# A change to a kernel

A Trainium2 kernel in raw Bass. Each change is traced through the code before it is run; then its result is given, and at the end why.

## The inputs

From the reference program:

~~~python
D_MODEL = 1024
BATCH = 1
SEQ = 1024
DEPTH = 1
DEC_BATCH = 8
DEC_SEQ = 1
PAST_LEN = 1024
PAGE_SIZE = 128
HEAD_DIM = 64
NSA_HEADS = 8
CMP_BLOCK = 32
SEL_BLOCK = 64
TOP_N = 16
WINDOW = 512
DIFF_HEADS = 4
DIFF_KV_HEADS = 2
DIFF_GROUP = DIFF_HEADS // DIFF_KV_HEADS
DIFF_VDIM = 2 * HEAD_DIM
NSA_WIDTH = NSA_HEADS * HEAD_DIM
DIFF_WIDTH = DIFF_HEADS * DIFF_VDIM
D_FF = ((8 * D_MODEL + 3 * 256 - 1) // (3 * 256)) * 256
Q_BLOCK = 128
CACHE_SIZES = (HEAD_DIM, HEAD_DIM, HEAD_DIM, HEAD_DIM, DIFF_KV_HEADS * 2 * HEAD_DIM, DIFF_KV_HEADS * DIFF_VDIM)
CACHE_W = sum(CACHE_SIZES)
WIN_W = 2 * HEAD_DIM
IN_SIZES = (NSA_WIDTH, CACHE_W, WIN_W, 3 * NSA_HEADS, DIFF_HEADS * 2 * HEAD_DIM, 2 * D_MODEL)
IN_W = sum(IN_SIZES)
FORCE_SCORE = 1e9
NEG_INF = -1e30
EPS = 1e-6
kernel_name = 'nsa_diffattn_gated_merge_step'
~~~

The reference program's inputs, by name, type and shape:

~~~text
x_prompt: float32 [1, 1024, 1024]
x_sample: float32 [8, 1, 1024]
cache_kv: float32 [1, 80, 128, 768]
state_win_kv: float32 [1, 8, 512, 128]
page_table: int32 [8, 8]
c_prompt: float32 [1, 1024]
c_sample: float32 [8, 1024]
w_ada: float32 [1, 1024, 6144]
b_ada: float32 [1, 6144]
norm1_g: float32 [1, 1024]
norm2_g: float32 [1, 1024]
w_in: float32 [1, 1024, 3992]
nsa_q_norm: float32 [1, 64]
nsa_k_norm: float32 [1, 3, 64]
nsa_cmp_wk: float32 [1, 32]
nsa_cmp_wv: float32 [1, 32]
nsa_cmp_pe: float32 [1, 32, 64]
diff_q_norm: float32 [1, 64]
diff_k_norm: float32 [1, 64]
diff_lambda: float32 [1, 4, 64]
diff_subln: float32 [1, 128]
w_br_nsa: float32 [1, 512, 1024]
w_br_diff: float32 [1, 512, 1024]
w_out: float32 [1, 1024, 1024]
w_ffn_in: float32 [1, 1024, 5632]
w_ffn_out: float32 [1, 2816, 1024]
~~~

## The kernel

This version passes the check below. Parts that the changes do not touch are left out, as marked.

~~~python
from contextlib import ExitStack
import numpy as np
from collections import namedtuple
import concourse.bass as bass
from concourse import mybir
F32 = mybir.dt.float32
F32R = mybir.dt.float32r
I32 = mybir.dt.int32
ALU = mybir.AluOpType
ACT = mybir.ActivationFunctionType
AX = mybir.AxisListType
ds = bass.ds
P = 128
D = 1024
KD = D // P
SEQ = 1024
TT = SEQ // P
NDEC = 8
NTOK = SEQ + NDEC
NC9 = NDEC + 1
HD = 64
# ... lines 22 to 28 left out
EPS = 1e-6
NEG = -1e30
LAM_INIT = 0.8 - 0.6 * 1.0
C_QN, C_CK, C_CV, C_SK, C_SV, C_DK, C_DV, C_WK, C_WV, C_G, C_QD, C_M = np.cumsum(
# ... lines 33 to 35 left out
ZCH = 324
NZCH = ZW // ZCH
MC = 2 * D
TCH = NTOK // 3
# ... lines 40 to 42 left out
class Scope:
# ... lines 44 to 56 left out
    def sb(self, name, shape, dt=F32, side=None):
        return self.stack.enter_context(self.nc.sbuf_tensor(f"{self.tag}_{name}", shape, dt, side=side or self.side))
    def ps(self, name, shape, dt=F32):
        return self.stack.enter_context(self.nc.psum_tensor(f"{self.tag}_{name}", shape, dt))
    def sem(self, name):
        self.sems.append(self.nc.alloc_semaphore(f"{self.tag}_{name}"))
        return self.sems[-1]
    def pool_sem(self, name):
        return self.nc.alloc_semaphore(f"{self.tag}_{name}")
def f32(ap):
    return ap.bitcast(F32)
def modulation_and_h(nc, io, g):
    ZC = 486
    NZ = ZW // ZC
    with Scope(nc, "mod") as s:
# ... lines 72 to 89 left out
        silu_done, cT_ps, cT_done = s.sem("silu"), s.sem("cT_ps"), s.sem("cT_done")
# ... lines 91 to 100 left out
        with nc.Block() as block:
# ... lines 102 to 196 left out
            def _(dve):
# ... lines 198 to 206 left out
                for n in range(NMOD):
# ... lines 208 to 233 left out
                    if n == FIRST:
# ... lines 235 to 240 left out
                        dve.tensor_copy(g.hT_hi[:, :, SEQ:NTOK], hs[:]).then_inc(coef, 1)
                        dve.wait_ge(coef, 4)
                        dve.tensor_tensor(g.hT_lo[:, :, SEQ:NTOK], hs[:], f32(g.hT_hi[:, :, SEQ:NTOK]), ALU.subtract).then_inc(coef, 1)
                mod_evacuated(NMOD - 1)
                for n in range(NMOD, NMOD + NZ):
# ... lines 246 to 251 stand in the diff
    ORDER = Z_ORDER
    g.tsel = a.sb("tsel", [P, SEQ])
# ... lines 254 to 256 left out
    g.rs = a.sb("rs", [P, TT, NG])
    rs = g.rs
    with Scope(nc, "z") as s:
        raw, hi0, lo0 = g.zraw[:], g.zhi[:], g.zlo[:]
        whi = [hi0, s.sb("whi1", [P, KD, ZCH], F32R)[:]]
        wlo = [lo0, s.sb("wlo1", [P, KD, ZCH], F32R)[:]]
        sq = [s.sb(f"sq{i}", [P, 8 * HD]) for i in range(2)]
        iot = s.sb("iot", [P, SEQ], I32)
        acc = [s.ps(f"acc{i}", [P, 512]) for i in range(6)]
        w_in, raw_free, w_hi, w_lo = s.sem("w_in"), s.sem("raw_free"), s.sem("w_hi"), s.sem("w_lo")
        acc_full, z_done = s.sem("acc_full"), s.sem("z_done")
        sqd, ssd, means, roots, chain, rs_q, gat = (s.sem(x) for x in ("sqd", "ssd", "means", "roots", "chain", "rs_q", "gat"))
        iota, tabs, keeps, qp = s.sem("iota"), s.sem("tabs"), s.sem("keeps"), s.sem("qp")
        w = io["w_in"][0].rearrange("(k p) n -> p k n", p=P)
        closing = {1: ((C_QD, 8, 14),), 3: ((C_QN, NH, 0),), 5: ((C_SK, 1, 8), (C_DK, 4, 9), (C_WK, 1, 13))}
        units = [(n, t) for n in range(NM6) for t in range(TT)]
        turns = {u: i for i, u in enumerate((n, t) for n, t in units if n in closing)}
        with nc.Block() as block:
            @block.sync
            def _(sp):
                for n, c in enumerate(ORDER):
# ... lines 278 to 337 left out
            def _(dve):
                k = [0]
                def link(ins):
                    k[0] += 1
                    ins.then_inc(chain, 1)
                    dve.wait_ge(chain, k[0])
# ... lines 344 to 355 left out
                def sums(n, t):
# ... lines 357 to 362 left out
                    dve.tensor_scalar(part, part, 1.0 / HD, EPS, ALU.mult, ALU.add).then_inc(means, 1)
                def inverse(n):
                    o, m = closing[n][0][2], sum(x[1] for x in closing[n])
                    dve.wait_ge(roots, n // 2 + 1)
                    dve.reciprocal(rs[:, :, o:o + m], rs[:, :, o:o + m]).then_inc(rs_q, 1)
                def normalise_queries(t):
# ... lines 369 to 374 stand in the diff
                        if n in closing:
# ... lines 376 to 380 left out
                        if n == 4:
                            if t == 0:
                                dve.wait_ge(rs_q, 2)
# ... lines 384 to 390 stand in the diff
                        pe.wait_ge(w_lo, n)
                    if u >= 6:
                        pe.wait_ge(z_done, u - 5)
                    for k in range(KD):
                        for q, (x, b) in enumerate(((g.hT_hi, whi), (g.hT_lo, whi), (g.hT_hi, wlo))):
                            mm = pe.matmul(acc[u % 6][:, 0:ZCH], x[:, k, tok], b[j][:, k, :],
                                           start=(k == 0 and q == 0), stop=(k == KD - 1 and q == 2))
# ... lines 398 to 404 stand in the diff
    g.rows_out = s.sem("rows_out")
def prepare_keys(nc, io, g, a):
    g.kkd = a.sb("kkd", [P, 4 * SEQ], F32R)
    g.kk = [a.sb(f"kk{i}", [P, SEQ], F32R) for i in range(2)]
    g.kk += [g.kkd[:, i * SEQ:(i + 1) * SEQ] for i in range(4)]
    g.kkc = a.sb("kkc", [P, 32], F32R)
# ... lines 411 to 418 stand in the diff
        kcs = s.sb("kcs", [32, 1])
        kcd = s.sb("kcd", [32, 2, HD])
# ... lines 421 to 427 stand in the diff
                act.wait_ge(cs, 3)
                act.activation(kcsq[:], kc[:], ACT.Square, accum_out=kcs[:]).then_inc(gat, 1)
# ... lines 430 to 437 stand in the diff
                for v in range(2):
                    for t in range(TT):
                        rhs = ckp[:, t, :] if v == 0 else g.z[:, t, C_CV:C_SK]
# ... lines 441 to 494 stand in the diff
def attention_stream():
# ... lines 496 to 535 left out
def attention(nc, io, g):
    items, jobs = attention_stream()
    NU = 2 * TT
# ... lines 539 to 569 left out
    with Scope(nc, "nsa") as s:
# ... lines 571 to 590 left out
        cs = s.sb("cs", [P, TT])
# ... lines 592 to 609 left out
        with nc.Block() as block:
# ... lines 611 to 643 left out
            def _(pe):
# ... lines 645 to 665 left out
                def values(t):
                    jb = jobs[t]
                    if jb.b == 0 and jb.group >= 2:
                        before = owner[jb.group - 2]
# ... lines 670 to 809 left out
            def _(dve):
# ... lines 811 to 823 left out
                def shares_of_two(t):
                    jb = jobs[t]
                    f, i, at, gate = jb.at // 4, jobs[t].tile, jb.at % NU - 3, jb.head * 3 + 1
                    low, high = sorted((i, TT - 1 - i))
# ... lines 828 to 965 left out
def tail(nc, io, g):
    KB = NH * HD // P
    NU = 4 * KB + 1
    NF = D_FF // P
    NO = 3 * KD
    LASTP = SEQ - 2 * TCH
    with Scope(nc, "tail") as s:
        pair = lambda a: a.rearrange("p (i k n) -> p i k n", i=2, n=P)
        raw, whi, wlo = pair(g.br_raw[:]), pair(g.br_hi[:]), pair(g.br_lo[:])
        raw, whi, wlo = ([a[:, i] for i in range(2)] for a in (raw, whi, wlo))
# ... lines 976 to 992 left out
        a_hi = [g.wo57[:, 2 * i * NTOK:(2 * i + 1) * NTOK] for i in range(2)]
        a_lo = [g.wo57[:, (2 * i + 1) * NTOK:(2 * i + 2) * NTOK] for i in range(2)]
        sg = [g.act[:, i * TCH:(i + 1) * TCH] for i in range(2)]
        av = [g.act[:, (2 + i) * TCH:(3 + i) * TCH] for i in range(2)]
        y = [flat(r)[:, i * D:(i + 1) * D] for r in raw_u for i in range(2)]
        aT, hs, d8, total_s, ones = g.aT, g.hs, g.d8, g.total_s, g.ones
# ... lines 999 to 1004 stand in the diff
        pg, pv = [bank[:, i, :] for i in (2, 0)], [bank[:, i, :] for i in (3, 1)]
        po = [bank[:, 4 + i, :] for i in range(4)]
        w_in, gate_in = [s.sem(f"w_in{i}") for i in range(2)], [s.sem(f"gate_in{i}") for i in range(2)]
        oT_ps, oT_hi_done, oT_split = s.sem("oT_ps"), s.sem("oT_hi_done"), s.sem("oT_split")
        raw_free, w_hi, w_lo, w_free, gate_free = (s.sem(x) for x in ("raw_free", "w_hi", "w_lo", "w_free", "gate_free"))
        br_full, prod, merged, m_hi_done, m_split = (s.sem(x) for x in ("br_full", "prod", "merged", "m_hi_done", "m_split"))
# ... lines 1011 to 1013 left out
        sq_done, added, ss_ps, mean, root, rs = (s.sem(x) for x in ("sq_done", "added", "ss_ps", "mean", "root", "rs"))
        t_done, h_hi_done, h_ready, hs_st, coef = (s.sem(x) for x in ("t_done", "h_hi_done", "h_ready", "hs_st", "coef"))
# ... lines 1016 to 1018 left out
        gate_full, val_full, silu_done, a_done, a_hi_done, a_ready = (
            s.sem(x) for x in ("gate_full", "val_full", "silu_done", "a_done", "a_hi_done", "a_ready"))
# ... lines 1021 to 1030 left out
        cols = [C_QN + k * P for k in range(KB)] + [C_QD + k * P for k in range(KB)]
        tok = lambda c: slice(c * TCH, (c + 1) * TCH)
        rows = lambda t: P if t < TT else NDEC
# ... lines 1034 to 1045 stand in the diff
        with nc.Block() as block:
            @block.sync
            def _(sp):
                with sp.Fori(0, KD // 2) as i:
                    for j in range(2):
                        n = i * 2 + j
                        sp.wait_ge(raw_free, n + 1)
                        sp.dma_start(raw[j][:, 0:KB, :], w_a[:, :, ds(n * P, P)]).then_inc(w_in[j], 16)
                        sp.dma_start(raw[j][:, KB:2 * KB, :], w_b[:, :, ds(n * P, P)]).then_inc(w_in[j], 16)
# ... lines 1055 to 1108 left out
            def act_output(act):
# ... lines 1110 to 1135 left out
                def hi_h(c, k):
                    v = c * KD + k
                    act.wait_ge(t_done, v + 1)
                    act.activation(h_hi[:, k, c * TCH:c * TCH + part_w(c)], t_n[v % 2][:, 0:part_w(c)], ACT.Identity,
                                   bias=g.modT[:, 3 * KD + k, NDEC:NC9]).then_inc(h_hi_done, 1)
# ... lines 1141 to 1151 left out
                for u in range(KD - 3, KD):
                    square(u)
# ... lines 1154 to 1164 stand in the diff
                        hi_hidden(act, 1, 1)
# ... lines 1166 to 1194 stand in the diff
                    if t >= 4:
                        act.wait_ge(y_out[t % 4], t // 4 * 16)
                    act.activation(y[t % 4][0:rows(t), 0:512], pg[t % 2][0:rows(t), :], ACT.Copy).then_inc(y_sb[0], 1)
            @block.scalar
            def _(act):
                act_merge(act)
# ... lines 1201 to 1232 stand in the diff
                    pe.wait_ge(prod, 6 + BR_ALL - 1)
                else:
                    pe.wait_ge(mean, c)
                pe.matmul(b_ss, ones[:], part[c % 2], start=True, stop=True).then_inc(ss_ps, 1)
            def pe_output(pe):
                def x_transposed(v):
                    t, half = v // 2, v % 2
                    if v < 2:
                        pe.wait_ge(prod, 6 + BR_ALL - 2)
# ... lines 1242 to 1253 left out
                for u in range(3 * KD):
# ... lines 1255 to 1261 left out
                    elif u >= 4:
                        pe.wait_ge(comb, comb_at(u - 4))
                    for k in range(KD):
                        for q, (w, h) in enumerate(((wo_hi, h_hi), (wo_lo, h_hi), (wo_hi, h_lo))):
                            mm = pe.matmul(b_out[u % 4][:, 0:TCH], w[n][:, k, :], h[:, k, tok(c)],
                                           start=(k == 0 and q == 0), stop=(k == KD - 1 and q == 2))
                    mm.then_inc(out_full, 1)
                    if c == 0:
                        x_transposed(2 * n)
# ... lines 1271 to 1277 stand in the diff
                for c in range(3):
# ... lines 1279 to 1296 stand in the diff
                c = p // 2
                pe.wait_ge(a_ready, f * 3 + c + 1)
                for k in range(p % 2 * 4, p % 2 * 4 + 4):
                    u = c * KD + k
                    pe.wait_ge(o_read, f * NO + u + 1)
                    for q, (a, w) in enumerate(((a_hi, ohi), (a_hi, olo), (a_lo, ohi))):
                        mm = pe.matmul(po[u % 4][:, 0:TCH], w[j][:, k * P:(k + 1) * P], a[j][:, tok(c)], start=(q == 0), stop=(q == 2))
# ... lines 1304 to 1336 left out
            def dve_merge(dve):
                def lo_branch(n, j):
                    dve.wait_ge(w_hi, n + 1)
                    dve.tensor_tensor(wlo[j], raw[j], f32(whi[j]), ALU.subtract).then_inc(w_lo, 1)
                    dve.wait_ge(w_lo, n + 1)
                    dve.sem_inc(raw_free, 1)
                def gated_product(n, j, c, b):
                    dve.wait_ge(br_full, n * 6 + c * 2 + b + 1)
                    gt = gate[j][:, b, tok(c)]
                    dve.tensor_tensor(gt, b_br[c * 2 + b][:, 0:TCH], gt, ALU.mult).then_inc(prod, 1)
                def merge(n, j, round):
                    lo_branch(n + 1, 1 - j)
                    dve.wait_ge(gate_in[j], round * 16 + 16)
# ... lines 1350 to 1355 stand in the diff
                    dve.tensor_tensor(channel(m_lo, n), gate[j][:, 0, :], f32(channel(m_hi, n)), ALU.subtract).then_inc(m_split, 1)
                    dve.wait_ge(m_split, n + 1)
                    dve.sem_inc(gate_free, 1)
                def merge_last(n, j):
                    dve.wait_ge(gate_in[j], n // 2 * 16 + 16)
                    for c in range(3):
                        for b in range(2):
                            gated_product(n, j, c, b)
                        dve.wait_ge(prod, n * 6 + c * 2 + 8)
                        both, first, second = m_hi[:, n, tok(c)], gate[j][:, 0, tok(c)], gate[j][:, 1, tok(c)]
# ... lines 1366 to 1391 left out
            def lo_output_weights(dve, n):
                dve.wait_ge(wo_hi_done, n + 1)
                dve.tensor_tensor(wo_lo[n], wo_raw[n % 2], f32(wo_hi[n]), ALU.subtract).then_inc(wo_split, 1)
            def split_hidden(dve, f, j):
                dve.wait_ge(u_hi_done, f + 1)
# ... lines 1397 to 1402 stand in the diff
                    b = b_out[u % 4]
                    dve.wait_ge(out_full, u + 1)
                    if c == 2:
                        dve.tensor_tensor(d8[:, n, :], b[:, LASTP:TCH], g.modT[:, 2 * KD + n, 0:NDEC], ALU.mult).then_inc(d8_done, 1)
                    here = x2T[:, n, c * TCH:c * TCH + part_w(c)]
                    dve.scalar_tensor_tensor(out=here, in0=b[:, 0:part_w(c)], scalar=g.modT[:, 2 * KD + n, NDEC:NC9], in1=here,
                                             op0=ALU.mult, op1=ALU.add).then_inc(comb, 1)
                    if c == 2:
                        late = x2T[:, n, SEQ:NTOK]
# ... lines 1412 to 1427 left out
                def scaled(c, k):
                    v = c * KD + k
                    w = part_w(c)
                    if v >= 2:
                        dve.wait_ge(h_ready, v - 1)
                    dve.scalar_tensor_tensor(out=t_n[v % 2][:, 0:w], in0=x2T[:, k, c * TCH:c * TCH + w], scalar=aT[:, k, NDEC:NC9],
                                             in1=rstd[:, 0:w], op0=ALU.mult, op1=ALU.mult).then_inc(t_done, 1)
                def lo_h(c, k):
                    v = c * KD + k
                    here = slice(c * TCH, c * TCH + part_w(c))
# ... lines 1438 to 1443 stand in the diff
                                      ALU.mult).then_inc(hs_st, 1)
                    dve.wait_ge(hs_st, 1)
# ... lines 1446 to 1451 left out
                    dve.tensor_tensor(h_lo[:, :, late], hs[:], f32(h_hi[:, :, late]), ALU.subtract).then_inc(hs_st, 1)
# ... lines 1453 to 1463 left out
                dve.sem_inc(raw_u_free, 1)
# ... lines 1465 to 1468 left out
                dve.sem_inc(raw_u_free, 1)
                dve.sem_inc(a_done, 1)
                for u in range(KD, 3 * KD):
# ... lines 1472 to 1487 stand in the diff
                dve.wait_ge(comb, comb_at(3 * KD - 1))
                dve.sem_inc(a_done, 1)
# ... lines 1490 to 1500 stand in the diff
                def split_output(f, j):
                    dve.wait_ge(o_hi_done, f + 1)
                    dve.tensor_tensor(olo[j], raw_o[j], f32(ohi[j]), ALU.subtract).then_inc(o_ready, 1)
                    dve.wait_ge(o_ready, f + 1)
                    dve.sem_inc(raw_o_free, 1)
                def gated(f, j, before=None):
                    for c in range(3):
                        n = f * 3 + c
# ... lines 1509 to 1517 stand in the diff
                        dve.tensor_tensor(a_lo[j][:, tok(c)], av[b], f32(a_hi[j][:, tok(c)]), ALU.subtract).then_inc(a_ready, 1)
                        if before is not None:
                            accumulate(before, 2 * c + 1)
# ... lines 1521 to 1580 left out
def gates_and_decode(nc, io, g):
    NM = MC // P
    NP = NDEC // 2
    R = 16
    NW = WINDOW // P
    NY = 11
    NK = NPAGE + 1
    HALVES = NM * 3 * 2
# ... lines 1589 to 1591 left out
    with Scope(nc, "dec") as s:
        raw = [s.sb(f"raw{i}", [P, KD, P]) for i in range(2)]
        whi = [s.sb(f"whi{i}", [P, KD, P], F32R) for i in range(2)]
        wlo = [s.sb(f"wlo{i}", [P, KD, P], F32R) for i in range(2)]
# ... lines 1596 to 1621 left out
        rs = s.sb("rs", [P, 2, 6, NK])
        kc = s.sb("kc", [32, 2, HD])
# ... lines 1624 to 1632 left out
        low = s.sb("low", [R, 16])
# ... lines 1634 to 1639 left out
        ps = s.sb("ps", [P, 3, R])
# ... lines 1641 to 1643 left out
        qs = [early[:, b * 1024:(b + 1) * 1024].rearrange("p (h x d) -> p h x d", h=NH, x=2) for b in range(3)]
# ... lines 1645 to 1649 left out
        dsq = sqt[0:NDEC].rearrange("p a t c -> p (a t c)")[:, 0:ZW]
        od = early[:, 0:NH * 5 * HD].rearrange("p (h c) -> p h c", h=NH)
        zraw, zhi, zlo = g.zraw[:], g.zhi[:], g.zlo[:]
        osq = sqt[0:NDEC].rearrange("p a t c -> p (a t c)")[:, 0:512].rearrange("p (j v) -> p j v", j=NDH)
        gacc = [s.ps(f"gacc{i}", [P, 512]) for i in range(2)]
        kt = [s.ps(f"kt{i}", [P, 512]) for i in range(2)]
        sc = s.ps("sc", [P, 512])
        ma = s.ps("ma", [P, 512])
        oa = s.ps("oa", [P, 512])
        odf = s.ps("odf", [P, 512])
        w_in = [s.pool_sem(f"w_in{i}") for i in range(2)]
        raw_free, w_hi, w_lo = s.sem("raw_free"), s.sem("w_hi"), s.sem("w_lo")
        acc_full, acc_free = s.sem("acc_full"), s.sem("acc_free")
# ... lines 1663 to 1667 left out
        dsq_done, dsq_free, q_ready, k_ready, q_ps, kn_ps, q_done, gat = (
            s.sem(x) for x in ("dsq_done", "dsq_free", "q_ready", "k_ready", "q_ps", "kn_ps", "q_done", "gat"))
        sq_done, sum_done, sv_done, kc_ps, kc_done, kcT_ps, kcT_sb, kt_full, kt_sb, kt_used = (
            s.sem(x) for x in ("sq_done", "sum_done", "sv_done", "kc_ps", "kc_done", "kcT_ps", "kcT_sb", "kt_full", "kt_sb", "kt_used"))
        ks_done, means, roots = s.sem("ks_done"), s.sem("means"), s.sem("roots")
        sC_ps, sC_max, sC_exp, pC_done, imp_ps, pCT_ps, pCT_sb, low_done, mask_ps = (
            s.sem(x) for x in ("sC_ps", "sC_max", "sC_exp", "pC_done", "imp_ps", "pCT_ps", "pCT_sb", "low_done", "mask_ps"))
# ... lines 1675 to 1681 stand in the diff
        sel3 = lambda a, n: a.rearrange("p (t x h) -> p t x h", t=n, x=2)
        with nc.Block() as block:
            @block.sync
            def _(sp):
                sp.dma_start(ptab[:], io["page_table"].rearrange("b n -> (b n)").unsqueeze(0)).then_inc(pt_in, 16)
                sp.dma_start(tab[:], io["dec_tab"]).then_inc(t_in, 16)
                sp.dma_start(io["new_d"], g.zd[:, C_CK:C_G]).then_inc(row_d, 16)
                sp.dma_start(io["kv_s"][0, :, 0, :], g.zd[:, C_CK:C_WK]).then_inc(rows_out, 16)
# ... lines 1690 to 1875 left out
            def _(pe):
                def gate_half(H):
                    G, half = H // 2, H % 2
                    n, c = G // 3, G % 3
                    tok = slice(c * TCH, (c + 1) * TCH)
# ... lines 1881 to 2027 left out
                for H in range(HALVES):
                    gate_half(H)
                    prepare(H)
                    for p in range(NP):
# ... lines 2032 to 2037 stand in the diff
                def link(ins):
                    n[0] += 1
                    ins.then_inc(chain, 1)
                    dve.wait_ge(chain, n[0])
# ... lines 2042 to 2077 left out
                def new_queries():
# ... lines 2079 to 2091 left out
                    for o, c, k in ((0, C_SK, 1), (1, C_DK, 4), (5, C_WK, 1)):
                        ins = dve.tensor_tensor(kns[:, o:o + k, :], zrow(c, k), rt(8 + o, k), ALU.mult)
# ... lines 2094 to 2133 left out
                def compressed_keys(p):
                    dve.wait_ge(roots, 2 * p + 2)
                    link(dve.reciprocal(kcr[:], kcr[:]))
                    for x in range(2):
                        ins = dve.scalar_tensor_tensor(out=kc[:, x, :], in0=kc[:, x, :], scalar=kcr[:, x:x + 1], in1=g.gain[0:32, 1, :],
# ... lines 2139 to 2152 left out
                def block_choice(p):
# ... lines 2154 to 2163 left out
                    for half in range(2):
                        ins = dve.tensor_tensor(lowx[:, half], low[:, half:16:2].unsqueeze(2).broadcast_to([R, NPAGE, 2]),
                                                tab[:, T_FIRST:T_MAP].unsqueeze(1).broadcast_to([R, NPAGE, 2]), ALU.mult)
                    ins.then_inc(low_done, 1)
                def scaled_scores(p):
# ... lines 2169 to 2177 left out
                    for at, m, j in ((S_SEL, NK, 0), (S_WIN, NW + 1, 5)):
                        ins = dve.tensor_tensor(sel3(sco[:, at:at + m * R], m), sel3(sc[:, at:at + m * R], m),
# ... lines 2180 to 2194 left out
                def shift(p):
                    dve.wait_ge(mb_ps, p + 1)
                    for i, (at, m) in enumerate(((S_SEL, NK), (S_DIF, NK), (S_WIN, NW + 1))):
                        part = sco[:, at:at + m * R].rearrange("p (t r) -> p t r", t=m)
                        ins = dve.tensor_tensor(part, part, ma[:, 368 + 32 * i:384 + 32 * i].unsqueeze(1).broadcast_to([P, m, R]), ALU.subtract)
# ... lines 2200 to 2205 left out
                def outputs(p):
# ... lines 2207 to 2213 left out
                    for i in range(4):
# ... lines 2215 to 2224 left out
                        else:
                            ins = dve.scalar_tensor_tensor(out=o, in0=a, scalar=weight[:, 4 + i:5 + i], in1=o, op0=ALU.mult, op1=ALU.add)
# ... lines 2227 to 2293 left out
                for nn in range(2):
                    ins = dve.tensor_tensor(do[:, 2 * nn:2 * nn + 2, :], od[:, 4 * nn:4 * nn + 2, 3 * HD:5 * HD], od[:, 4 * nn + 2:4 * nn + 4, 3 * HD:5 * HD], ALU.add)
# ... lines 2296 to 2305 left out
def trunk_step(nc, io):
    g = Globals()
    Scope.cleared = []
    with Scope(nc, "g") as s:
        g.ident = s.sb("ident", [P, P])
# ... lines 2311 to 2322 left out
        g.hT_hi = h.sb("hT_hi", [P, KD, NTOK], F32R)
        g.hT_lo = h.sb("hT_lo", [P, KD, NTOK], F32R)
        c = Scope(nc, "c", side="right")
        g.zdo = c.sb("zdo", [NDEC, 2 * NH * HD])
        g.gain = c.sb("gain", [P, 6, HD])
# ... lines 2328 to 2334 left out
        with Scope(nc, "dz", side="right") as dz:
# ... lines 2336 to 2339 left out
            g.zraw = h.sb("zraw", [P, KD, ZCH])
            g.zhi, g.zlo = (h.sb(x, [P, KD, ZCH], F32R) for x in ("zhi", "zlo"))
            h.sb("pad", [P, 2 * NPAGE * 512 - 3 * KD * ZCH])
            g.z_next = h.sem("z_next")
            gates_and_decode(nc, io, g)
        zs = Scope(nc, "zs", side="right")
        g.z = zs.sb("z", [P, TT, ZW])
        with Scope(nc, "a", side="right") as a:
# ... lines 2348 to 2367 left out
                g.oT_hi = o.sb("oT_hi", [P, KD, NTOK], F32R)
                g.oT_lo = o.sb("oT_lo", [P, KD, NTOK], F32R)
# ... lines 2370 to 2404 left out
~~~

## The check

Each version is built for the chip and then run in the instruction-level simulator with its race detector on. The run must end, and the outputs must be finite and agree with the reference within bounds. A version can fail by a data race, a semaphore race, a deadlock, NaN or inf, wrong values, a read of memory that it has not written, or a refusal by the build. The simulator fills memory that was never written with NaN and refuses most reads of bytes that still belong to an earlier tile. The race detector takes semaphore waits and drains, with what follows from them, as order. Queue order serves between TensorE's matmuls and transposes, except in the row-tile case below; on another engine it does not order a compute instruction's write after an earlier compute instruction's read, whatever the distance. It also counts as data races, when nothing orders them, two engines on one PSUM bank and 32-partition quadrant, reads included; two matmuls from different row tiles of one tiling mode into one bank and quadrant; and two Pool instructions in which different Q7 cores both read or both write the same 16 partitions, the cores being counted from each operand's start partition. A wait on an engine's compute instruction covers its earlier compute instructions. Most reads of SBUF or PSUM bytes last written under another tensor's name are refused, padding included.

## Change 1, to the kernel above

~~~diff
--- before.py
+++ after.py
@@ -246,6 +246,7 @@
                     c = (n - NMOD) * ZC
                     dve.wait_ge(mod_ps, n + 1)
                     dve.tensor_copy(g.zd[:, c:c + ZC], pm[n % 3][0:NDEC, 0:ZC]).then_inc(z_sb, 1)
+Z_AHEAD = 4
 Z_ORDER = [4, 5, 0, 1, 2, 3]
 def project_token_major(nc, io, g, a):
     NM6 = ZW // ZCH
@@ -369,6 +370,7 @@
                     q = g.z[:, t, C_QN:C_CK].rearrange("p (a b) -> p a b", b=HD)
                     link(dve.tensor_tensor(q, q, rs[:, t, 0:8].unsqueeze(2).broadcast_to([P, 8, HD]), ALU.mult))
                     link(dve.tensor_tensor(q, q, g.gain[:, 0:1, :].broadcast_to([P, 8, HD]), ALU.mult))
+                link(dve.tensor_tensor(g.gain[:, 5, :], g.gain[:, 5, :], g.gain[:, 4, :], ALU.mult))
                 split(1)
                 for n in range(NM6):
                     for t in range(TT):
@@ -384,7 +386,10 @@
                             normalise_queries(t)
             @block.tensor
             def _(pe):
+                pe.sem_inc(acc_full, Z_AHEAD)
                 for u, (n, t) in enumerate(units):
+                    if u < Z_AHEAD:
+                        continue
                     j = n % 2
                     tok = slice(t * P, (t + 1) * P)
                     if t == 0 and n:
@@ -398,7 +403,7 @@
                     mm.then_inc(acc_full, 1)
 NORMS = [(C_QN, NH, 0), (C_SK, 1, 8), (C_DK, 4, 9), (C_WK, 1, 13), (C_QD, 8, 14)]
 NG = 22
-KEYS = [(C_SK, 8, 1), (C_WK, 13, 2)] + [(C_DK + HD * i, 9 + i, 3) for i in range(4)]
+KEY_PAIRS = [((C_SK, 8, 1), (C_WK, 13, 2)), ((C_DK, 9), (C_DK + HD, 10)), ((C_DK + 2 * HD, 11), (C_DK + 3 * HD, 12))]
 def attention_tiles(g, s):
     g.oss = s.sb("oss", [P, TT, NDH])
     g.G = s.sb("G", [P, TT, 24])
@@ -411,8 +416,7 @@
     g.vcb = a.sb("vcb", [P, 4, HD])
     with Scope(nc, "keys") as s:
         rs = g.rs
-        knorm = s.sb("knorm", [P, TT, HD])
-        kdup = [s.sb(f"kdup{i}", [P, TT, 2, HD]) for i in range(2)]
+        kn = [s.sb(f"kn{i}", [P, TT, 2, HD]) for i in range(2)]
         ckp = s.sb("ckp", [P, TT, HD])
         kc = s.sb("kc", [32, HD])
         kcsq = s.sb("kcsq", [32, HD])
@@ -421,7 +425,9 @@
         pk = [s.ps(f"pk{i}", [P, SEQ]) for i in range(2)]
         pcmp = s.ps("pcmp", [32, 2, HD])
         pkc = s.ps("pkc", [P, 32])
-        qs, kn, kd, kt, khi, klo, cp, cs, gat = (s.sem(n) for n in ("qs", "kn", "kd", "kt", "khi", "klo", "cp", "cs", "gat"))
+        qs, scaled, k_ready, kt, khi, klo, cp, cs, gat, kcd_done, kc_ps = (
+            s.sem(n) for n in ("qs", "scaled", "k_ready", "kt", "khi", "klo", "cp", "cs", "gat", "kcd_done", "kc_ps"))
+        upper = [slice(0, HD), slice(HD, P)]
         with nc.Block() as block:
             @block.scalar
             def _(act):
@@ -430,8 +436,9 @@
                 act.wait_ge(cs, 4)
                 act.activation(kcs[:], kcs[:], ACT.Sqrt).then_inc(gat, 1)
                 for i in range(6):
-                    act.wait_ge(kt, i + 1)
-                    act.activation(g.kk[i][:], pk[i % 2][:], ACT.Copy).then_inc(khi, 1)
+                    own = upper[i % 2]
+                    act.wait_ge(kt, i // 2 + 1)
+                    act.activation(g.kk[i][own, :], pk[i // 2 % 2][own, :], ACT.Copy).then_inc(khi, 1)
             @block.tensor
             def _(pe):
                 pe.wait_ge(cp, 1)
@@ -441,54 +448,62 @@
                         mm = pe.matmul(pcmp[:, v, :], g.wcmp[:, v, 28 - 4 * t:60 - 4 * t], rhs,
                                        start=(t == 0), stop=(t == TT - 1))
                     mm.then_inc(cs, 1)
-                for i in range(6):
-                    pe.wait_ge(kd, i + 1)
-                    if i >= 2:
-                        pe.wait_ge(klo, i - 1)
+                for i in range(3):
+                    if i == 2:
+                        pe.wait_ge(klo, 2)
+                        pe.wait_ge(kcd_done, 1)
+                        pe.transpose(pkc[:], kcd[:].rearrange("p a b -> p (a b)"), g.ident[0:32, 0:32]).then_inc(kc_ps, 1)
+                    pe.wait_ge(k_ready, i + 1)
                     for t in range(TT):
-                        mm = pe.transpose(pk[i % 2][:, t * P:(t + 1) * P], kdup[i % 2][:, t].rearrange("p a b -> p (a b)"), g.ident[:])
+                        mm = pe.transpose(pk[i % 2][:, t * P:(t + 1) * P], kn[i % 2][:, t].rearrange("p a b -> p (a b)"), g.ident[:])
                     mm.then_inc(kt, 1)
-                pe.wait_ge(kd, 7)
-                pe.transpose(pkc[:], kcd[:].rearrange("p a b -> p (a b)"), g.ident[0:32, 0:32]).then_inc(kt, 1)
             def low(dve, i):
+                own, other = upper[i % 2], upper[1 - i % 2]
                 dve.wait_ge(khi, i + 1)
-                dve.tensor_tensor(g.kk[i][HD:P, :], pk[i % 2][HD:P, :], f32(g.kk[i][HD:P, :]), ALU.subtract).then_inc(klo, 1)
+                dve.tensor_tensor(g.kk[i][other, :], pk[i // 2 % 2][own, :], f32(g.kk[i][own, :]), ALU.subtract).then_inc(klo, 1)
             @block.vector
             def _(dve):
                 dve.tensor_tensor(ckp[:], g.z[:, 0:TT, C_CK:C_CV], g.pe4[:].unsqueeze(1).broadcast_to([P, TT, HD]), ALU.add).then_inc(cp, 1)
                 dve.memset(g.vcb[:], 0.0).then_inc(qs, 1)
+                for x, (c, slot, gain) in enumerate(KEY_PAIRS[0]):
+                    dve.tensor_tensor(kn[0][:, :, x, :], g.z[:, 0:TT, c:c + HD],
+                                      rs[:, 0:TT, slot:slot + 1].broadcast_to([P, TT, HD]), ALU.mult).then_inc(scaled, 1)
+                for x, (c, slot, gain) in enumerate(KEY_PAIRS[0]):
+                    dve.wait_ge(scaled, x + 1)
+                    dve.tensor_tensor(kn[0][:, :, x, :], kn[0][:, :, x, :],
+                                      g.gain[:, gain + 1, :].unsqueeze(1).broadcast_to([P, TT, HD]), ALU.mult).then_inc(scaled, 1)
+                dve.wait_ge(scaled, 4)
+                dve.sem_inc(k_ready, 1)
+                def diff_keys(i):
+                    c, slot = KEY_PAIRS[i][0]
+                    if i == 2:
+                        dve.wait_ge(kt, 1)
+                    dve.tensor_tensor(kn[i % 2][:], g.z[:, 0:TT, c:c + 2 * HD].rearrange("p t (x d) -> p t x d", x=2),
+                                      rs[:, 0:TT, slot:slot + 2].unsqueeze(3).broadcast_to([P, TT, 2, HD]), ALU.mult).then_inc(k_ready, 1)
+                diff_keys(1)
                 dve.wait_ge(qs, 1)
                 dve.wait_ge(cs, 2)
+                dve.tensor_copy(kc[:], pcmp[:, 0, :]).then_inc(cs, 1)
+                diff_keys(2)
+                dve.wait_ge(gat, 1)
+                dve.tensor_scalar(kcs[:], kcs[:], 1.0 / HD, EPS, ALU.mult, ALU.add).then_inc(cs, 1)
                 for h in range(4):
                     dve.tensor_copy(g.vcb[32 * h:32 * h + 32, h, :], pcmp[:, 1, :]).then_inc(qs, 1)
-                dve.tensor_copy(kc[:], pcmp[:, 0, :]).then_inc(cs, 1)
-                dve.wait_ge(gat, 1)
-                dve.tensor_scalar(kcs[:], kcs[:], 1.0 / HD, EPS, ALU.mult, ALU.add).then_inc(cs, 1)
-                for i, (c, slot, gain) in enumerate(KEYS):
-                    if i >= 1:
-                        dve.wait_ge(kd, i)
-                    dve.tensor_tensor(knorm[:], g.z[:, 0:TT, c:c + HD],
-                                      rs[:, 0:TT, slot:slot + 1].broadcast_to([P, TT, HD]), ALU.mult).then_inc(kn, 1)
-                    dve.wait_ge(kn, i + 1)
-                    if i >= 2:
-                        dve.wait_ge(kt, i - 1)
-                    gk = g.gain[:, gain + 1, :]
-                    dve.tensor_tensor(kdup[i % 2][:], knorm[:].unsqueeze(2).broadcast_to([P, TT, 2, HD]),
-                                      gk.unsqueeze(1).unsqueeze(1).broadcast_to([P, TT, 2, HD]), ALU.mult).then_inc(kd, 1)
-                    if i >= 1:
-                        low(dve, i - 1)
-                low(dve, 5)
                 dve.wait_ge(gat, 2)
                 dve.reciprocal(kcs[:], kcs[:]).then_inc(cs, 1)
                 dve.wait_ge(cs, 5)
                 dve.tensor_scalar(kc[:], kc[:], kcs[:, 0:1], None, ALU.mult).then_inc(cs, 1)
                 dve.wait_ge(cs, 6)
                 dve.tensor_tensor(kcd[:], kc[:].unsqueeze(1).broadcast_to([32, 2, HD]),
-                                  g.gain[0:32, 1:2, :].broadcast_to([32, 2, HD]), ALU.mult).then_inc(kd, 1)
-                dve.wait_ge(kt, 7)
+                                  g.gain[0:32, 1:2, :].broadcast_to([32, 2, HD]), ALU.mult).then_inc(kcd_done, 1)
+                for i in range(2):
+                    low(dve, i)
+                dve.wait_ge(kc_ps, 1)
                 dve.tensor_copy(g.kkc[:], pkc[:]).then_inc(cs, 1)
                 dve.wait_ge(cs, 7)
                 dve.tensor_tensor(g.kkc[HD:P, :], pkc[HD:P, :], f32(g.kkc[HD:P, :]), ALU.subtract).then_inc(cs, 1)
+                for i in range(2, 6):
+                    low(dve, i)
 def key_chunks(n):
     return [(c, min(n, c + 512)) for c in range(0, n, 512)]
 Job = namedtuple("Job", "sparse at head tile b k0 k1 group")
@@ -999,6 +1014,7 @@
         m_hi, m_lo = h_hi, h_lo = g.words_hi, g.words_lo
         bank = s.ps("bank", [P, 8, 512])
         b_br = [bank[:, i, :] for i in range(6)]
+        b_turn = [bank[:, i, :] for i in range(2, 8)]
         b_out = [bank[:, i, :] for i in (6, 7, 0, 1)]
         b_x = [bank[:, i, :] for i in (2, 3)]
         b_ss = bank[:, 4, 0:TCH]
@@ -1034,12 +1050,13 @@
         part_w = lambda c: TCH if c < 2 else LASTP
         comb_at = lambda u: u + 1 if u < 2 * KD else 2 * (u + 1) - 2 * KD
         MERGED = KD + 2
+        NORM_AT = {3: (0, 1, 2), 4: (3, 4, 5), 5: (6, 7)}
         BR_ALL = 6 * KD
         def oT(u):
             if u < NU - 1:
-                half = slice(u % 2 * 512, u % 2 * 512 + 512)
-                return b_br[u % 6], g.oT_hi[:, u // 2, half], g.oT_lo[:, u // 2, half]
-            return (b_br[u % 6][:, 0:2 * KB * NDEC].rearrange("p (k t) -> p k t", k=2 * KB), g.oT_hi[:, :, SEQ:NTOK],
+                half = slice(u // KD * 512, u // KD * 512 + 512)
+                return b_turn[u % 6], g.oT_hi[:, u % KD, half], g.oT_lo[:, u % KD, half]
+            return (b_turn[u % 6][:, 0:2 * KB * NDEC].rearrange("p (k t) -> p k t", k=2 * KB), g.oT_hi[:, :, SEQ:NTOK],
                     g.oT_lo[:, :, SEQ:NTOK])
         def channel(a, n):
             return a[:, n, :] if isinstance(n, int) else a[:, ds(n, 1), :].rearrange("p a t -> p (a t)")
@@ -1154,11 +1171,10 @@
                 for u in range(KD, 3 * KD):
                     c, n = u // KD, u % KD
                     square(u)
-                    if n == 1:
+                    if n == 2:
                         rooted(c - 1)
-                    elif 2 <= n < 6:
-                        hi_h(c - 1, 2 * n - 4)
-                        hi_h(c - 1, 2 * n - 3)
+                    for k in NORM_AT.get(n, ()):
+                        hi_h(c - 1, k)
                     if (c, n) == (1, 6):
                         hi_hidden(act, 0, 0)
                     if (c, n) == (2, 6):
@@ -1166,29 +1182,35 @@
                 rooted(2)
                 for k in range(KD):
                     hi_h(2, k)
+                    if k == 5:
+                        silu(act, 0, 0, 0)
             def hi_hidden(act, f, j):
                 act.wait_ge(u_in[j], (f - j) * 16 + 32)
                 act.activation(uhi[j], raw_u[j], ACT.Copy).then_inc(u_hi_done, 1)
+            def silu(act, f, j, c):
+                n = f * 3 + c
+                act.wait_ge(gate_full, n + 1)
+                act.wait_ge(a_done, n + 1)
+                act.activation(sg[(j + c) % 2], pg[(j + c) % 2][:, 0:TCH], ACT.Silu).then_inc(silu_done, 1)
             def act_ffn(act):
                 def hi_output(f, j):
                     act.wait_ge(o_in[j], (f - j) * 8 + 16)
                     act.activation(ohi[j], raw_o[j], ACT.Copy).then_inc(o_hi_done, 1)
-                def silu(f, j):
-                    for c in range(3):
-                        n = f * 3 + c
-                        act.wait_ge(gate_full, n + 1)
-                        act.wait_ge(a_done, n + 1)
-                        act.activation(sg[(j + c) % 2], pg[(j + c) % 2][:, 0:TCH], ACT.Silu).then_inc(silu_done, 1)
-                        if c == 0:
-                            hi_output(f, j)
-                silu(0, 0)
+                def silus(f, j):
+                    silu(act, f, j, 0)
+                    hi_output(f, j)
+                    for c in range(1, 3):
+                        silu(act, f, j, c)
+                hi_output(0, 0)
+                for c in range(1, 3):
+                    silu(act, 0, 0, c)
                 with act.Fori(0, NF // 2 - 1) as i:
                     for j in range(2):
                         f = i * 2 + j
                         act.wait_ge(val_full, f * 3 + 3)
                         hi_hidden(act, f + 2, j)
-                        silu(f + 1, 1 - j)
-                silu(NF - 1, 1)
+                        silus(f + 1, 1 - j)
+                silus(NF - 1, 1)
                 act.wait_ge(u_ready, NF)
                 for t in range(TT + 1):
                     act.wait_ge(y_ps, 2 * t + 1)
@@ -1201,32 +1223,49 @@
                 act_output(act)
                 act_ffn(act)
             def pe_merge(pe):
-                for u in range(NU):
+                def turned(u):
                     if u >= 6:
                         pe.wait_ge(oT_split, u - 5)
                     if u < NU - 1:
+                        col = cols[u % KD]
                         for q in range(4):
-                            mm = pe.transpose(b_br[u % 6][:, q * P:(q + 1) * P], g.z[:, u % 2 * 4 + q, cols[u // 2]:cols[u // 2] + P], g.ident[:])
+                            mm = pe.transpose(b_turn[u % 6][:, q * P:(q + 1) * P], g.z[:, u // KD * 4 + q, col:col + P], g.ident[:])
                     else:
                         for k in range(2 * KB):
-                            mm = pe.transpose(b_br[u % 6][:, k * NDEC:(k + 1) * NDEC], g.zdo[:, k * P:(k + 1) * P],
+                            mm = pe.transpose(b_turn[u % 6][:, k * NDEC:(k + 1) * NDEC], g.zdo[:, k * P:(k + 1) * P],
                                               g.ident[0:NDEC, 0:NDEC])
                     mm.then_inc(oT_ps, 1)
+                def branch(j, c, b):
+                    for k in range(b * KB, (b + 1) * KB):
+                        for q, (w, o) in enumerate(((whi, g.oT_hi), (wlo, g.oT_hi), (whi, g.oT_lo))):
+                            mm = pe.matmul(b_br[c * 2 + b][:, 0:TCH], w[j][:, k, :], o[:, k, tok(c)],
+                                           start=(k == b * KB and q == 0), stop=(k == (b + 1) * KB - 1 and q == 2))
+                    mm.then_inc(br_full, 1)
+                def products(n, j, first):
+                    for c in range(first, 3):
+                        pe.wait_ge(prod, n * 6 + c * 2 + 2)
+                        for b in range(2):
+                            branch(j, c, b)
+                for u in range(13):
+                    turned(u)
+                pe.wait_ge(oT_split, KD)
+                pe.wait_ge(w_lo, 1)
+                pe.wait_ge(prod, 2)
+                branch(0, 0, 0)
+                for u in range(13, 15):
+                    turned(u)
+                branch(0, 0, 1)
+                for u in range(15, NU):
+                    turned(u)
                 pe.wait_ge(oT_split, NU)
-                with pe.Fori(0, KD // 2) as i:
+                products(0, 0, 1)
+                pe.wait_ge(w_lo, 2)
+                products(1, 1, 0)
+                with pe.Fori(0, KD // 2 - 1) as i:
                     for j in range(2):
-                        n = i * 2 + j
+                        n = i * 2 + j + 2
                         pe.wait_ge(w_lo, n + 1)
-                        for c in range(3):
-                            pe.wait_ge(prod, n * 6 + c * 2 + 2)
-                            for b in range(2):
-                                for k in range(b * KB, (b + 1) * KB):
-                                    for q, (w, o) in enumerate(((whi, g.oT_hi), (wlo, g.oT_hi), (whi, g.oT_lo))):
-                                        mm = pe.matmul(b_br[c * 2 + b][:, 0:TCH], w[j][:, k, :], o[:, k, tok(c)],
-                                                       start=(k == b * KB and q == 0), stop=(k == (b + 1) * KB - 1 and q == 2))
-                                mm.then_inc(br_full, 1)
-                        pe.wait_ge(br_full, n * 6 + 6)
-                        pe.sem_inc(w_free, 1)
+                        products(n, j, 0)
             def squares_summed(pe, c):
                 pe.wait_ge(added, (c + 1) * (KD - 1))
                 if c == 0:
@@ -1271,7 +1310,7 @@
                         x_transposed(2 * n + 1)
                         if n == KD - 1:
                             x_transposed(2 * TT)
-                    elif n == 0:
+                    elif n == 1:
                         squares_summed(pe, c - 1)
             def hidden(pe, f, j, before=None):
                 pe.wait_ge(u_ready, f + 1)
@@ -1279,18 +1318,18 @@
                     n = f * 3 + c
                     b = (j + c) % 2
                     if before is None:
-                        pe.wait_ge(h_ready, c + 1)
+                        pe.wait_ge(h_ready, (c + 1) * KD)
                     pe.wait_ge(a_done, n + 1)
                     for v, (banks, full) in enumerate(((pg, gate_full), (pv, val_full))):
                         for k in range(KD):
                             for q, (w, h) in enumerate(((uhi, h_hi), (ulo, h_hi), (uhi, h_lo))):
                                 mm = pe.matmul(banks[b][:, 0:TCH], w[j][:, v * KD + k, :], h[:, k, tok(c)],
                                                start=(k == 0 and q == 0), stop=(k == KD - 1 and q == 2))
+                            if before is None and (c, v, k) == (0, 0, 4):
+                                squares_summed(pe, 2)
                         mm.then_inc(full, 1)
                         if before is not None:
                             output(pe, before, 1 - j, 2 * c + v)
-                        elif (c, v) == (0, 0):
-                            squares_summed(pe, 2)
             def output(pe, f, j, p):
                 if p == 0:
                     pe.wait_ge(o_ready, f + 1)
@@ -1350,6 +1389,7 @@
                     for c in range(3):
                         for b in range(2):
                             gated_product(n, j, c, b)
+                    dve.sem_inc(w_free, 1)
                     dve.wait_ge(prod, n * 6 + 12)
                     dve.tensor_tensor(gate[j][:, 0, :], gate[j][:, 0, :], gate[j][:, 1, :], ALU.add).then_inc(merged, 1)
                     dve.wait_ge(m_hi_done, n + 1)
@@ -1397,6 +1437,11 @@
                 dve.tensor_tensor(ulo[j], raw_u[j], f32(uhi[j]), ALU.subtract).then_inc(u_ready, 1)
                 dve.wait_ge(u_ready, f + 1)
                 dve.sem_inc(raw_u_free, 1)
+            def activated(dve, f, j, c):
+                n, b = f * 3 + c, (j + c) % 2
+                dve.wait_ge(silu_done, n + 1)
+                dve.wait_ge(val_full, n + 1)
+                dve.tensor_tensor(av[b], pv[b][:, 0:TCH], sg[b], ALU.mult).then_inc(a_done, 1)
             def dve_output(dve):
                 def combined(u):
                     c, n = u // KD, u % KD
@@ -1438,6 +1483,12 @@
                     dve.wait_ge(h_hi_done, v + 1)
                     dve.scalar_tensor_tensor(out=h_lo[:, k, here], in0=t_n[v % 2][:, 0:part_w(c)], scalar=g.modT[:, 3 * KD + k, NDEC:NC9],
                                              in1=f32(h_hi[:, k, here]), op0=ALU.add, op1=ALU.subtract).then_inc(h_ready, 1)
+                def normalised(c, ks):
+                    for i in range(0, len(ks), 2):
+                        for k in ks[i:i + 2]:
+                            scaled(c, k)
+                        for k in ks[i:i + 2]:
+                            lo_h(c, k)
                 def decode_h():
                     late = slice(SEQ, NTOK)
                     dve.tensor_tensor(hs[:], x2T[:, :, late], rstd[:, LASTP:TCH].unsqueeze(1).broadcast_to([P, KD, NDEC]),
@@ -1472,16 +1523,12 @@
                     c, n = u // KD, u % KD
                     combined(u)
                     summed(u - 1)
-                    if n == 1:
+                    if n == 2:
                         rooted(c - 1)
-                    elif 2 <= n < 6:
-                        for k in (2 * n - 4, 2 * n - 3):
-                            scaled(c - 1, k)
-                        for k in (2 * n - 4, 2 * n - 3):
-                            lo_h(c - 1, k)
+                    normalised(c - 1, NORM_AT.get(n, ()))
                     if (c, n) == (1, 6):
                         split_hidden(dve, 0, 0)
-                    if (c, n) == (2, 4):
+                    if (c, n) == (2, 2):
                         dve.sem_inc(raw_o_free, 2)
                     if (c, n) == (2, 6):
                         split_hidden(dve, 1, 1)
@@ -1490,11 +1537,9 @@
                 summed(3 * KD - 1)
                 rooted(2)
                 decode_h()
-                for k in range(0, KD, 2):
-                    for i in range(2):
-                        scaled(2, k + i)
-                    for i in range(2):
-                        lo_h(2, k + i)
+                normalised(2, range(0, 6))
+                activated(dve, 0, 0, 0)
+                normalised(2, range(6, KD))
                 dve.wait_ge(h_ready, 3 * KD)
                 dve.sem_inc(o_read, 4)
             def dve_ffn(dve):
@@ -1509,9 +1554,8 @@
                         if before is not None:
                             accumulate(before, 2 * c)
                         b = (j + c) % 2
-                        dve.wait_ge(silu_done, n + 1)
-                        dve.wait_ge(val_full, n + 1)
-                        dve.tensor_tensor(av[b], pv[b][:, 0:TCH], sg[b], ALU.mult).then_inc(a_done, 1)
+                        if before is not None or c:
+                            activated(dve, f, j, c)
                         dve.wait_ge(a_done, n + 3)
                         dve.tensor_copy(a_hi[j][:, tok(c)], av[b]).then_inc(a_hi_done, 1)
                         dve.wait_ge(a_hi_done, n + 1)
@@ -1675,7 +1719,7 @@
         nm_done, nmT_ps, diag_done, mb_ps, shifted, exps, sums, pv, o_done = (
             s.sem(x) for x in ("nm_done", "nmT_ps", "diag_done", "mb_ps", "shifted", "exps", "sums", "pv", "o_done"))
         o_out, od_in = s.pool_sem("o_out"), s.sem("od_in")
-        z_in, z_hi, z_lo = s.sem("z_in"), s.sem("z_hi"), s.sem("z_lo")
+        z_in, z_hi, z_lo, z_early = s.sem("z_in"), s.sem("z_hi"), s.sem("z_lo"), s.sem("z_early")
         w = io["w_in"][0].rearrange("(k p) n -> p k n", p=P)
         NLOAD = 20
         zrow = lambda c, k: g.zd[:, c:c + k * HD].rearrange("p (a b) -> p a b", b=HD)
@@ -2032,6 +2076,18 @@
                         h = H - OFF - STEP * p
                         if 0 <= h < STEP:
                             decode(p, h)
+                pe.wait_ge(z_lo, 1)
+                for t in range(Z_AHEAD):
+                    if t < 2:
+                        pe.wait_ge(acc_free, HALVES // 2 - 1 + t)
+                    else:
+                        pe.wait_ge(kt_sb, NP * NY)
+                    for k in range(KD):
+                        for q, (x, b) in enumerate(((g.hT_hi, zhi), (g.hT_lo, zhi), (g.hT_hi, zlo))):
+                            mm = pe.matmul((gacc + kt)[t][:, 0:ZCH], x[:, k, t * P:(t + 1) * P], b[:, k, :],
+                                           start=(k == 0 and q == 0), stop=(k == KD - 1 and q == 2))
+                    mm.then_inc(z_early, 1)
+                pe.wait_ge(z_early, Z_AHEAD)
             @block.vector
             def _(dve):
                 n = [0]
~~~

### Trace

1. Hunks in order.
- New `Z_AHEAD = 4`.
- `project_token_major`, VectorE: `g.gain[:, 5, :]` is multiplied in place by row 4.
- Same function, TensorE: `pe.sem_inc(acc_full, Z_AHEAD)`, and units 0..3 are skipped.
- `KEYS` becomes `KEY_PAIRS`. `kn` replaces `knorm`/`kdup`. New semaphores are `scaled`, `k_ready`, `kcd_done`, `kc_ps`. Odd keys sit with the high part in partitions 64..127.
- Tail: `b_turn` uses banks 2..7, `oT` is reordered, `NORM_AT` is added, and one silu and one product move earlier.
- `pe_merge`: the first branch products are placed between turns, and `w_free` moves to VectorE.
- `h_ready` waits become `(c + 1) * KD`, and `squares_summed(pe, 2)` moves inside a group.
- `gates_and_decode`: new semaphore `z_early`, and four TensorE groups into `(gacc + kt)[t]`.

2. Gain row. `link(...)` increments `chain` and waits, so the in-place product is complete before `split(1)`. Rows 4 and 5 exist in `[P, 6, HD]`. Is the key gain still applied? The old difference key used `gain + 1 = 4`, and the product q·k carries both gains, so moving row 4 into query row 5 is algebraically sound. The line that reads row 5 is left out.

3. Counts of the skipped units. `acc_full` becomes 4 at once, then unit 4's last matmul makes it 5. Unit 4 writes `acc[4]` and unit 5 `acc[5]`. Unit 6 waits `z_done >= 1` before `acc[0]`. The counts hold. The skipped body for n = 0 had no weight wait, since its guard is `if t == 0 and n`.

4. Who writes units 0..3? In the decode scope, `mm = pe.matmul((gacc + kt)[t][:, 0:ZCH], ...)` with t = 0, 1, 2, 3 writes gacc0, gacc1, kt0, kt1.
- Slots: HALVES = 16·3·2 = 96, so G runs 0..47. t = 0 waits `acc_free >= 47` (G = 46, gacc0 read) and t = 1 waits 48 (G = 47, gacc1 read).
- t = 2, 3 wait `kt_sb >= 4·11 = 44`.
- Weights: `pe.wait_ge(z_lo, 1)` covers the split of `zhi`/`zlo`.
- The final wait on `z_early` 4 completes the groups. Each group starts with `start` in its own bank, so no other group's bits are cleared.

5. Under which name are those bytes read? The next scope still allocates `acc = [s.ps(f"acc{i}", [P, 512]) for i in range(6)]` in `Scope(nc, "z")`, and `ps` names the tensors `{tag}_{name}`: z_acc0..z_acc3. The bytes were last written as dec_gacc0, dec_gacc1, dec_kt0, dec_kt1. The first four PSUM tensors of each scope would be the same banks 0..3, which the design needs for its values. Does anything write z_acc0..3 before they are evacuated? The only printed writer in that block is `acc[u % 6]`, which now begins at u = 4 with acc[4]; acc[0] is first written at u = 6, after `z_done >= 1`. That count reports evacuation of unit 0. So unit 0's read comes before any write under its own name. The evacuation lines are left out, but no printed hunk moves them to the old handles. By contrast, `g.zhi` and `g.zlo` cross the scopes as the same tensors. The check refuses most reads of bytes last written under another tensor's name. If the banks were different, the read would find never-written memory. Either way the read has no valid writer. This suspicion stands.

6. Can something in the decode scope fail earlier? The new matmuls use legal operands: K = 128, 324 columns, one bank each. `z_lo` is produced on VectorE; whether its input load depends on anything after the last decode is in left-out lines. No printed wait of another engine depends on `z_early`, so no cycle is visible.

7. Keys. DVE raises `scaled` to 4, then `k_ready` to 1, and `diff_keys(1)` makes it 2. `diff_keys(2)` waits `kt >= 1` before reusing kn[0], making 3. PE pair 2 waits `klo >= 2` before rewriting pk[0].
- `low(0)` needs khi 1, which needs kt 1. `low(1)` needs khi 2. `kcd_done` comes before them. PE then transposes pkc, and `kc_ps` frees DVE. No cycle.
- Bank conflict? ACT's copy for i = 1 reads pk[0] partitions 64..127 while `low(0)` reads 0..63. The Trainium skill's PSUM page states that different quadrants of one bank do not collide. Closed.
- `cs` runs 1, 2 from PE, then 3 copy, 4 mean, 5 reciprocal, 6 scale, 7 copy; the waits 3, 4, 5, 6, 7 match.
- Odd `kk[i]` now has its low part in partitions 0..63. A consumer that contracts all 128 partitions is indifferent, and one that takes only 0..63 is not; those lines are left out.

8. Tail turns. NU = 17. Turns 0..12 use banks 2..7, and `branch(0, 0, 0)` uses bank 0, so no overlap. It reads k 0..3, tokens 0..343, covered by `oT_split >= 8`. `branch(0, 0, 1)` uses bank 1. Banks 2..5 are reused only after `oT_split >= NU`. PE now also waits `w_lo >= 1` and `prod >= 2` before turn 13. If VectorE gave these only after all 17 splits, that would be a cycle; its order is left out, so this stays open.

9. `w_free`. The DVE increment follows six `gated_product` calls, each waiting `br_full` up to n·6 + 6, so PE has read the weights. Closed for n below the last. `merge_last` gives none; the waiters are not printed.

10. Hidden layer start. `h_ready >= 8` is met in chunk 1. `squares_summed(pe, 2)` writes bank 4 while the open group is in bank 2 (pg[0]), so its bits survive. ACT runs `hi_h(2, 5)`, then silu; DVE finishes k = 0..5, then `activated`, which needs gate_full, val_full and silu_done at 1. PE supplies `gate_full` and `val_full` in its chunk 0, which also holds `squares_summed(pe, 2)`, and ACT's silu supplies `silu_done`. k = 6, 7 follow, and c = 2 then finds `h_ready` 24. No cycle. NORM_AT covers k = 0..7 exactly once.

11. Weighing. The cross-scope read of z_acc0..3 is met first, on every schedule, before keys and tail run. The possible merge deadlock and the key layout come later and rest on unseen lines. The forecast is a refused read at the first evacuation of the token-major projection. The remaining doubt is whether that refusal applies to PSUM handed on this way.

Verdict before the run: it reads memory that it has not written, or goes out of bounds (chance of passing: 19 in 100).

### Result

The version read memory that it had not written, or went out of bounds.

~~~text
RuntimeError: Attempt to read data for psum tensor z_acc0 (id: 17) accessed memory that's potentially conflicting with
  - dec_gacc0 (line 60, 
~~~

## Trying a fix

Step 5 found it: the message's z_acc0 is the first read of a unit that the decode block wrote as dec_gacc0. The list is cut there; z_acc1 to z_acc3 have the same slip. The repair must carry one tensor per early unit across both scopes.

~~~diff
--- before.py
+++ after.py
@@ -264,5 +264,5 @@
         sq = [s.sb(f"sq{i}", [P, 8 * HD]) for i in range(2)]
         iot = s.sb("iot", [P, SEQ], I32)
-        acc = [s.ps(f"acc{i}", [P, 512]) for i in range(6)]
+        acc = g.z_acc + [s.ps(f"acc{i}", [P, 512]) for i in range(Z_AHEAD, 6)]
         w_in, raw_free, w_hi, w_lo = s.sem("w_in"), s.sem("raw_free"), s.sem("w_hi"), s.sem("w_lo")
         acc_full, z_done = s.sem("acc_full"), s.sem("z_done")
@@ -402,4 +402,5 @@
                                            start=(k == 0 and q == 0), stop=(k == KD - 1 and q == 2))
                     mm.then_inc(acc_full, 1)
+    g.z_psum.close()
 NORMS = [(C_QN, NH, 0), (C_SK, 1, 8), (C_DK, 4, 9), (C_WK, 1, 13), (C_QD, 8, 14)]
 NG = 22
@@ -1696,6 +1697,7 @@
         zraw, zhi, zlo = g.zraw[:], g.zhi[:], g.zlo[:]
         osq = sqt[0:NDEC].rearrange("p a t c -> p (a t c)")[:, 0:512].rearrange("p (j v) -> p j v", j=NDH)
-        gacc = [s.ps(f"gacc{i}", [P, 512]) for i in range(2)]
-        kt = [s.ps(f"kt{i}", [P, 512]) for i in range(2)]
+        g.z_psum = ExitStack()
+        g.z_acc = [g.z_psum.enter_context(nc.psum_tensor(f"z_early_acc{i}", [P, 512], F32)) for i in range(Z_AHEAD)]
+        gacc, kt = g.z_acc[0:2], g.z_acc[2:4]
         sc = s.ps("sc", [P, 512])
         ma = s.ps("ma", [P, 512])
~~~

The four tensors now live from the decode scope until the projection has closed, so write and read share a name. Decode still takes eight banks, the projection six, and the four are released before the keys ask for six. The new risk is a left-out PSUM allocation between the two scopes, or a release order the allocator refuses. The unseen merge order and the consumers of the turned keys could still hide a second fault. Chance of passing: 72 in 100.

The patched version passed the check.

The run confirms that the four sums are now read under the name that wrote them; the patched version was not run on a chip. The patch cures the fault: write and read now use the same tensor, and placement no longer rests on two scopes allocating alike. It adds no wait and takes nothing of the change back. The tensors could instead belong to `h`, which already holds `g.zhi` and `g.zlo`, only if `h` closes before the keys take their six banks; where it closes is left out. The forecast's two allocation risks did not arise. Other hunks ran only together.

## Why change 1 failed

The check's rule decides: most reads of bytes last written under another tensor's name are refused, this evacuation's among them, whatever bank they lie in. Before the change none of the projection's sums crossed a scope: `project_token_major` ran every unit itself, so each accumulator's matmuls wrote it under its own name before that unit was evacuated.

On a chip the failing version would probably read the right sums. A PSUM bank has no name, the first four allocations of both scopes appear to coincide (the message shows it for the first pair), `acc_free` and `kt_sb` guard the old contents, and `pe.wait_ge(z_early, Z_AHEAD)` completes the groups. Not run.

The trace in hindsight. The forecast was right, and step 5 decided it. One side remark in step 5 is wrong: on other banks the read would not simply find never-written memory, since the decode scope's eight one-bank tensors (gacc, kt, sc, ma, oa, odf) fill all eight PSUM banks, so any other bank would also belong to a decode tensor. The conclusion does not rest on it. Recounted: HALVES 96, acc_free 47 and 48, kt_sb 44, NU 17, tokens 0..343, cs 1 to 7 (the last subtraction, which step 7 does not list, makes it 8). Steps 2, 7, 8 and 9 left doors open on lines left out: the reader of gain row 5, consumers of the odd keys, VectorE's order in the merge, and the `w_free` waiters. The patched version keeps all those lines and passes, so in the simulator none of them is a fault. Step 11's doubt, whether the refusal covers PSUM handed on this way, is settled by the message. Step 5's equal placement was inferred; the message confirms it for the first pair only.

To carry over. When work is moved ahead into an earlier scope and its result stays in PSUM or SBUF, check that the later reader uses the same tensor, allocated to live from the write to the last read, and not a fresh tensor that merely lands on the same bytes.
